# A change to a kernel

A Trainium2 kernel in raw Bass. Each change is traced through the code before it is run; then its result is given, and at the end why.

## The inputs

From the reference program:

~~~python
D_MODEL = 1024
BATCH = 1
SEQ = 256
DEPTH = 1
D_MIX = D_MODEL
ATTN_WIDTH = D_MIX // 2
CONV_WIDTH = D_MIX - ATTN_WIDTH
N_HEADS = 8
HEAD_DIM = ATTN_WIDTH // N_HEADS
CONV_KERNEL = 31
MOBA_BLOCK = 256
MOBA_TOPK = 3
Q_CHUNK = 64
ROPE_THETA = 10000.0
D_FF = -(-8 * D_MODEL // (3 * 256)) * 256
EPS = 1e-6
D_IN = 3 * ATTN_WIDTH + 2 * CONV_WIDTH
DEPTH_2 = 2
CHUNK = 64
Q_BLOCK = 128
N_MIXERS = 2
N_HEADS_2 = 16
HEAD_DIM_2 = 64
D_ATT = N_HEADS_2 * HEAD_DIM_2
SSM_GROUP = 16
D_SSM = D_MODEL
N_GROUPS = D_SSM // SSM_GROUP
STATE = 64
_FF_RAW = -(-8 * D_MODEL // 3)
D_FF_2 = -(-_FF_RAW // 256) * 256
N_FOX = (DEPTH_2 + 1) // 2
N_S5 = DEPTH_2 // 2
DT_MIN = 1e-3
DT_MAX = 1e-1
_drawn_inputs = setup_inputs
def setup_inputs(seed=0):
    out = dict(first_inputs(seed))
    for name, value in second_inputs(seed + 1).items():
        if name != "x":
            out[name + "_2"] = value
    return out
def setup_inputs(seed=0):
    import zlib
    import numpy as np
    out = dict(_drawn_inputs(seed))
    spreads = {}
    factors = {'norm1_g': 3.243,
     'glu_b': 3.31,
     'q_norm_g': 8.0,
     'k_norm_g': 8.0,
     'conv_ln_g': 3.288,
     'conv_ln_b': 3.356,
     'norm2_g': 2.704,
     'fox_q_gain_2': 4.9,
     'fox_k_gain_2': 4.862,
     's5_lam_re_2': 200.0,
     'mix_post_gain_2': 12.055,
     'ffn_pre_gain_2': 7.476,
     'ffn_post_gain_2': 42.208,
     's5_log_dt_2': 54.784,
     's5_lam_im_2': 50.032,
     's5_b_re_2': 64.0,
     's5_b_im_2': 64.0,
     's5_c_re_2': 64.0,
     's5_c_im_2': 64.0}
    for name, (base, spread) in spreads.items():
        noise = np.random.default_rng([zlib.crc32(name.encode()), seed]).standard_normal(out[name].shape)
        drawn = base * np.exp(spread * noise) if base else spread * noise
        out[name] = jnp.asarray(drawn.astype(out[name].dtype))
    for name, factor in factors.items():
        out[name] = (out[name] * factor).astype(out[name].dtype)
    return out
~~~

## The kernel

This version passes the check below. Parts that the changes do not touch are left out, as marked.

~~~python
import math
from contextlib import ExitStack
import numpy as np
import concourse.bass as bass
from concourse import mybir
F32 = mybir.dt.float32
F32R = mybir.dt.float32r
BF16 = mybir.dt.bfloat16
ACT = mybir.ActivationFunctionType
ALU = mybir.AluOpType
AX = mybir.AxisListType
P = 128
TOK = 256
RT = TOK // P
D = 1024
KT = D // P
# ... lines 17 to 29 left out
SC = 16
T = 8
NCH = TOK // T
GB = 4
NBLK = NG // GB
UNIT = 2048
RAW = 4
RING = 2
NEG = -3.0e38
NORMS = ("n1", "q", "k", "ln", "f1", "fp", "blk0", "blk1", "blk2", "blk3", "pm0", "f2", "pf0", "s", "pm1", "f3", "pf1")
NORM_COUNTS = {st: 1 if st in ("q", "k", "ln") or st[:3] == "blk" else RT for st in NORMS}
class Program:
# ... lines 42 to 46 left out
    KINDS = {
        "nat_ready": (("n1", "ao", "f1", "fp", "fo", "f2", "s", "f3"), 2),
        "transposed": (("n1", "ao", "f1", "fp", "fo", "f2", "s", "f3"), 8),
        "high_ready": (("n1", "ao", "f1", "fp", "fo", "f2", "s", "yg", "f3"), 8),
        "act_ready": (("n1", "ao", "f1", "fp", "fo", "f2", "s", "yg", "f3"), 8),
        "squares": (("n1", "f1", "fp", "pm0", "f2", "pf0", "s", "pm1", "f3", "pf1"), 2),
        "head_sums": (("q", "k", "ln", "blk0", "blk1", "blk2", "blk3"), 1),
        "var": (NORMS, NORM_COUNTS), "rstd": (NORMS, NORM_COUNTS),
        "first": (("o1", "f1", "o2", "f2", "o3", "f3"), 1),
        "x_ready": (("f1", "fp", "pm0", "pf0", "pm1", "pf1"), 2),
        "normed": (("pm0", "pf0", "pm1", "pf1"), 2),
        "sq": (("q", "k", "blk0", "blk1", "blk2", "blk3"), 2),
        "silu": (("f1", "f2", "f3"), FP), "prod": (("f1", "f2", "f3"), FP),
        "ghigh": (("f1", "f2", "f3"), FP), "glow": (("f1", "f2", "f3"), FP),
# ... lines 61 to 74 left out
    def sem(self, name):
        shared, _ = self.resolve(name)
        if shared not in self.sems:
            self.sems[shared] = self.ctx.enter_context(self.nc.semaphore(shared))
        return self.sems[shared]
    def past(self, name, value):
        return self.sem(name), self.resolve(name)[1] + value
    def plan_units(self):
# ... lines 83 to 113 left out
        ffn("f1", io["w_gate"][0], io["w_up"][0], io["w_down"][0])
# ... lines 115 to 119 left out
        ffn("f2", io["ffn_w_gate_2"][0], io["ffn_w_up_2"][0], io["ffn_w_down_2"][0])
# ... lines 121 to 123 left out
        ffn("f3", io["ffn_w_gate_2"][1], io["ffn_w_up_2"][1], io["ffn_w_down_2"][1])
    def place(self):
# ... lines 126 to 179 left out
        self.BB1, self.BB2 = pen("BB1", [P, NG, SC]), pen("BB2", [P, NG, SC])
        self.C12 = pen("C12", [P, 2, NG, SC])
        self.C1, self.C2 = self.C12[:, 0], self.C12[:, 1]
        self.F1, self.F2 = pen("F1", [P, NG, T + 1]), pen("F2", [P, NG, T + 1])
        self.G1, self.G2 = pen("G1", [P, NG, T]), pen("G2", [P, NG, T])
        pen = Pen(W0)
        self.rtb = pen("rtb", [P, 2, GB, T, SC])
        self.ob = pen("ob", [P, 2, GB, T + 1, SC])
        self.otmp = pen("otmp", [P, GB, T + 1, SC])
        self.rsb = pen("rsb", [P, 2, GB, P])
        self.ksb = pen("ksb", [P, 2, 2 * P])
        pen = Pen(W0)
        self.Bri = pen("Bri", [P, 2, NG, SC])
        self.btmp = pen("btmp", [P, NG, SC])
        self.AR, self.AI = pen("AR", [P, NG, T + 1]), pen("AI", [P, NG, T + 1])
# ... lines 195 to 238 left out
        self.Uall = pen("Uall", [P, 16, 4, NCH])
# ... lines 240 to 243 left out
        self.uT = self.nat[:].rearrange("p h (t j c) -> p h t j c", t=T, j=4)
        self.TTab = at("TTab", [P, NG, P], F32, R0)
        self.sgT, self.yoT = (at(n, [P, KT, TOK], F32, R0 + 8192 * i) for i, n in enumerate(("sgT", "yoT")))
        self.yoH, self.yoL = (at(n, [P, KT, TOK], F32R, R0 + 8192 * i) for i, n in ((2, "yoH"), (3, "yoL")))
        self.ygT = at("ygT", [P, KT, TOK], F32, self.where["Uall"])
        self.V = at("Vst", [P, NG, NCH], F32, self.where["actH"])
        self.W = at("Wst", [P, NG, NCH], F32, self.where["actL"])
        self.Ur = at("Ur", [P, 16, T, SC], F32, self.where["actL"])
        self.Vc = at("Vc", [P, 16, P], F32, self.where["actL"])
        self.Ysb = at("Ysb", [P, T, 16, SC], F32, self.where["CT"])
        self.ctmp1 = at("ctmp1", [P, NG, 16], F32, self.where["Uall"])
        self.ctmp2 = at("ctmp2", [P, NG, 16], F32, self.where["Uall"] + 4096)
# ... lines 256 to 258 left out
        self.Kd = dr("K_dram", [P, NBLK, 2 * P])
# ... lines 260 to 262 left out
    def load_unit(self, sp, n0, view, it=0):
        n = n0 + 4 * it
        if n0 >= RAW:
            sp.wait_ge(self.lo_done, n - RAW + 1)
        k = view.shape[1]
        dst = self.wraw[:, n0 % RAW, :].rearrange("p (k c) -> p k c", k=k)
        sp.dma_start(dst, view).then_inc(self.landed[n0 % RAW], 16)
# ... lines 270 to 342 left out
    def pe_turn(self, pe, st, banks, n=KT, scaled=True):
        def one(kt, r):
            out = self.tp_spot(kt, banks)[:, r * P:(r + 1) * P]
            cols = slice(kt * P, (kt + 1) * P)
            if scaled:
                return pe.matmul(out, self.x[:, r, cols], self.rdiag[:, r, :], start=True, stop=True)
            return pe.transpose(out, self.nat[:, r, cols], self.ident[:])
        early = len(banks) if scaled else 0
        for r in range(RT):
            pe.wait_ge(*self.past(st + "_nat_ready", r + 1))
            for kt in range(early):
                last = one(kt, r)
                if r == RT - 1:
                    last.then_inc(self.sem(st + "_transposed"), 1)
        for kt in range(early, n):
            if kt >= len(banks):
                pe.wait_ge(*self.past(st + "_act_ready", kt - len(banks) + 1))
            for r in range(RT):
                last = one(kt, r)
            last.then_inc(self.sem(st + "_transposed"), 1)
    def act_turn(self, act, st, banks, n=KT, gain=None):
        for kt in range(n):
            act.wait_ge(*self.past(st + "_transposed", kt + 1))
            g = 1.0 if gain is None else self.vec[:, gain + kt:gain + kt + 1]
            act.activation(self.actH[:, kt, :], self.tp_spot(kt, banks), ACT.Copy, scale=g)\
               .then_inc(self.sem(st + "_high_ready"), 1)
    def dve_turn(self, dve, st, banks, n=KT, gain=None):
        for kt in range(n):
            dve.wait_ge(*self.past(st + "_high_ready", kt + 1))
            hi = self.actH[:, kt, :].bitcast(F32)
            if gain is None:
                i = dve.tensor_tensor(self.actL[:, kt, :], self.tp_spot(kt, banks), hi, ALU.subtract)
            else:
                i = dve.scalar_tensor_tensor(self.actL[:, kt, :], self.tp_spot(kt, banks),
                                             self.vec[:, gain + kt:gain + kt + 1], hi, ALU.mult, ALU.subtract)
            i.then_inc(self.sem(st + "_act_ready"), 1)
    def act_squares(self, act, st, src, r, *ready):
        act.wait_ge(*ready)
        act.activation(self.nat[:, r, :], src, ACT.Square, accum_out=self.ss[:, r:r + 1])\
# ... lines 382 to 404 left out
    def dve_postnorm(self, dve, st, base, gain, gain_ready, gain_value):
        dve.wait_ge(*self.past(gain_ready, gain_value))
        g = gain[:].rearrange("p (a b) -> p a b", a=2)
# ... lines 408 to 425 left out
    def act_pair(self, act, st, n0, a, f0, it=0, f_step=0):
# ... lines 427 to 434 left out
        dst = self.gH[:, bass.ds(2 * f, 2), :] if f_step else self.gH[:, 2 * f:2 * f + 2, :]
        act.activation(dst, self.prod[:].rearrange("p (a b) -> p a b", a=2), ACT.Copy)\
# ... lines 437 to 452 left out
    def over_pairs(self, eng, one, prep=None):
# ... lines 454 to 456 left out
        with eng.Fori(0, (FP - 1) // 2) as it:
# ... lines 458 to 494 left out
    def pool_prep(self, pool, b0, it=0, step=0):
        b = b0 + step * it
        half = b0 // 2 + it if step else b0 // 2
        done = self.sem("prep_pool")
# ... lines 499 to 502 left out
        g = bass.ds(GB * b, GB) if step else slice(GB * b, GB * b + GB)
        def times(out, f, w, n):
            return pool.tensor_tensor(out, f[:, g, :].unsqueeze(3).to_broadcast([P, GB, n, SC]),
                                      w[:, g, :].unsqueeze(2).to_broadcast([P, GB, n, SC]), ALU.mult)
        if b0 > 0:
            pool.wait_ge(done, 6 * b)
        r, o, t = self.rtb[:, s], self.ob[:, s], self.otmp
        times(r, self.G1, self.BB1, T).then_inc(done, 1)
        times(t[:, :, 0:T, :], self.G2, self.BB2, T).then_inc(done, 1)
        pool.wait_ge(done, 6 * b + 2)
        pool.tensor_tensor(r, r, t[:, :, 0:T, :], ALU.add).then_inc(done, 1)
        times(o, self.F1, self.C1, T + 1).then_inc(done, 1)
        pool.wait_ge(done, 6 * b + 3)
        times(t[:], self.F2, self.C2, T + 1).then_inc(done, 1)
        pool.wait_ge(done, 6 * b + 5)
        pool.tensor_tensor(o, o, t[:], ALU.add).then_inc(done, 1)
    def pe_prep(self, pe, a, b0, it=0, step=0):
# ... lines 520 to 525 left out
        for i in range(GB):
# ... lines 527 to 529 left out
        for i in range(GB):
            last = pe.matmul(self.ps[32 * i:32 * i + 32, a + 3, 0:P],
                             self.rtb[:, s, i, T - 2:T, :].rearrange("p t c -> p (t c)"),
                             self.ob[:, s, i, 0:T, :].rearrange("p t c -> p (t c)"), start=True, stop=True)
        last.then_inc(self.sem("prep_kmul"), 1)
    def act_prep(self, act, a, b0, it=0, step=0):
# ... lines 536 to 540 left out
        act.activation(self.rsb[:, s], self.ps[:, a + 2, :].rearrange("p (i c) -> p i c", i=GB), ACT.Copy)\
# ... lines 542 to 546 left out
        g = bass.ds(GB * b, GB) if step else slice(GB * b, GB * b + GB)
        stored = self.sem(f"prep_stored{s}")
        act.dma_start(self.Rd[:, g, :], self.rsb[:, s]).then_inc(stored, 16)
        act.dma_start(self.Kd[:, bass.ds(b, 1) if step else slice(b, b + 1), :], self.ksb[:, s:s + 1])\
           .then_inc(stored, 16)
        act.dma_start(self.Od[:, g, :].rearrange("p g (t c) -> p g t c", c=SC),
                      self.ob[:, s, :, 1:T + 1, :]).then_inc(stored, 16)
# ... lines 554 to 621 left out
    def pe_heads(self, pe, st, src, heads, ready, value, banks, first_fill):
        pe.wait_ge(*self.past(ready, value))
        w = src.shape[-1]
        for f in range((heads[1] - heads[0]) // 2):
# ... lines 626 to 628 left out
            for i in range(2):
                for r in range(RT):
                    c = (2 * i + r) * P
                    last = pe.transpose(self.ps[0:w, banks[n % 2], c:c + P], src[:, r, heads[0] + 2 * f + i, :],
                                        self.ident[:])
            last.then_inc(self.sem(st + "_heads_in"), 1)
    def act_heads(self, act, st, dst, heads, banks, first_fill):
        w = dst.shape[0]
        for f in range((heads[1] - heads[0]) // 2):
# ... lines 638 to 640 left out
            act.activation(dst[:, h:h + 2, :], self.ps[0:w, banks[n % 2], :].rearrange("p (h t) -> p h t", h=2),
                           ACT.Copy).then_inc(self.sem(st + "_heads_out"), 1)
class Chain:
    def __init__(self, eng, sem):
        self.eng, self.sem, self.n = eng, sem, 0
# ... lines 646 to 649 left out
    def wait(self, n=None):
        self.eng.wait_ge(self.sem, self.n if n is None else n)
# ... lines 652 to 750 left out
def pool_s5_inputs(m, c, pool):
    s = m.small
    pool.wait_ge(*m.past("b_in", 16))
    z = [s[n][:].unsqueeze(2).to_broadcast([P, NG, SC]) for n in ("zr", "zi")]
# ... lines 755 to 759 left out
def pool_s5_powers(m, c, pool):
    powers(c, pool, m.AR, m.AI, (m.small["ar"][:], m.small["ai"][:]), m.atmp, m.atmp2, T + 1)
    pool.memset(m.zero1[:], 0.0).then_inc(m.sem("powers"), 1)
def s5_power_tables(m):
    up, dn = slice(0, 64), slice(64, 128)
    rev = slice(T - 1, None, -1)
    parts = []
    for out, top, sign_t, bottom, sign_b, ks in (
            (m.F1, m.AR, 1.0, m.AI, -1.0, slice(0, T + 1)), (m.F2, m.AI, -1.0, m.AR, -1.0, slice(0, T + 1)),
# ... lines 769 to 771 left out
def pool_s5_phases(m, c, pool):
# ... lines 773 to 775 left out
    while n < T:
# ... lines 777 to 779 left out
        c.step(pool.tensor_tensor(t[3], mg, mg, ALU.mult))
        c.wait()
        c.step(pool.tensor_tensor(cr, t[0], t[1], ALU.subtract))
        c.step(pool.tensor_scalar(ci, t[2], 2.0, None, ALU.mult))
        c.step(pool.tensor_copy(mg, t[3]))
        c.wait()
        n *= 2
    powers(c, pool, m.CT, m.ST, (cr, ci), m.ctmp1, m.ctmp2, NCH)
    c(pool.tensor_scalar(m.ST[64:128, :, :], m.ST[64:128, :, :], -1.0, None, ALU.mult))
    c.step(pool.memset(m.D0[:, :, 0:1], 0.0))
    c.step(pool.tensor_copy(m.D0[:, :, 1:NCH], mg.unsqueeze(2).to_broadcast([P, NG, NCH - 1])))
# ... lines 791 to 796 stand in the diff
def build(nc, io, out):
    with ExitStack() as ctx:
        m = Program(nc, ctx, io)
        sem, ps, first = m.sem, m.ps, m.first
        nmax, rsum, rinv = m.nmax, m.rsum, m.rinv
        block = ctx.enter_context(nc.Block())
        X_IN = io["x"][0]
        @block.sync
        def _(sp):
            for r in range(RT):
                sp.dma_start(m.x[:, r, :], X_IN[r * P:(r + 1) * P, :]).then_inc(sem(f"x_in{r}"), 16)
            def ffn(st, wg, wu):
                n = first[st + ".up"]
                def pair(n0, c, it):
                    for i, w in enumerate((wg, wu)):
                        v = w[:, bass.ds(c, 256)] if it is not None else w[:, c:c + 256]
                        m.load_unit(sp, n0 + i, v.rearrange("(k p) c -> p k c", p=P), 0 if it is None else it)
                pair(n, 0, None)
                with sp.Fori(0, (FP - 1) // 2) as it:
                    for j in range(2):
                        pair(n + 2 + 2 * j, 256 * (1 + j) + 512 * it, it)
                return n + 2 * FP
            n = 0
            starts = {first["f1.up"]: ("f1", io["w_gate"][0], io["w_up"][0]),
                      first["f2.up"]: ("f2", io["ffn_w_gate_2"][0], io["ffn_w_up_2"][0]),
                      first["f3.up"]: ("f3", io["ffn_w_gate_2"][1], io["ffn_w_up_2"][1])}
            while n < len(m.units):
                if n in starts:
                    n = ffn(*starts[n])
# ... lines 826 to 835 stand in the diff
                sp.wait_ge(*m.past("pf1_x_ready", r + 1))
                sp.dma_start(out[0, r * P:(r + 1) * P, :], m.x[:, r, :]).then_inc(sem("stored"), 16)
            sp.wait_ge(*m.past("stored", 16 * RT))
        @block.gpsimd
        def _(pool):
            c = pool_constants(m, pool)
            m.pool_rstd(pool, "n1", D, "n1_squares")
            pool.wait_ge(*m.past("qk_in", 16 * 2))
            for i in (0, 2):
                c(pool.tensor_scalar(m.qkg[:, i, :], m.qkg[:, i, :], HD ** -0.5, None, ALU.mult))
            for i in range(2):
# ... lines 847 to 860 left out
            def conv(k0, k1):
                acc = m.cacc[:, 2, :]
                for k in range(k0, k1):
                    w = m.taps[:, 4 * k + 2:4 * k + 3].to_broadcast([P, TOK])
                    src, out = m.hpad[:, 2, k:k + TOK], acc if k == 0 else m.ctmp[:]
                    c(pool.tensor_tensor(out, src, w, ALU.mult))
# ... lines 867 to 881 left out
            m.pool_rstd(pool, "f1", D, "f1_squares")
# ... lines 883 to 893 left out
            m.pool_rstd(pool, "fp", D, "fp_squares")
# ... lines 895 to 905 left out
            m.pool_rstd(pool, "f2", D, "f2_squares")
# ... lines 907 to 911 left out
                g = slice(16 * j, 16 * j + 16)
                pool.tensor_tensor(m.V[:, g, :], m.V[:, g, :], m.CT[:, g, :], ALU.mult).then_inc(sem("vc"), 1)
            for j in range(4):
                pool.wait_ge(*m.past("zs_done", j + 1))
                g = slice(16 * j, 16 * j + 16)
                pool.tensor_tensor(m.W[:, g, :], m.W[:, g, :], m.CT[:, g, :], ALU.mult).then_inc(sem("zc"), 1)
            m.pool_rstd(pool, "pm1", D, "pm1_squares")
            m.pool_rstd(pool, "f3", D, "f3_squares")
            m.pool_rstd(pool, "pf1", D, "pf1_squares")
        @block.tensor
        def _(pe):
# ... lines 923 to 929 stand in the diff
                if name == "v":
                    pe.wait_ge(*m.past("glu", 4))
                for h in range(2):
                    m.mm_half_k(pe, first[name] + h, banks, h)
            m.pe_heads(pe, "a1", m.qn[:].rearrange("p r (h d) -> p r h d", d=HD), (0, H1), "q_ready", 2, (2, 3), 0)
            m.pe_heads(pe, "a1", m.kn[:].rearrange("p r (h d) -> p r h d", d=HD), (0, H1), "k_ready", 2, (2, 3),
                       H1 // 2)
            pe.wait_ge(*m.past("a1_heads_out", H1))
            pe.wait_ge(*m.past("v_out", 2))
            def conv_and_norm(i):
                h, part = divmod(i, 3)
# ... lines 941 to 959 left out
                                             start=(j == 0), stop=(j == 3))
                    last.then_inc(sem("ln_second"), 1)
            m.pe_attention(pe, "a1", (0, H1), m.qt, m.kt1, m.vn, m.p1, m.pt1, (4, 5), (6, 7),
                           lambda r, h: ps[:, r, h * HD:(h + 1) * HD], conv_and_norm)
            m.pe_turn(pe, "ao", (0, 1, 2), n=4, scaled=False)
            n = first["o1"]
            ao = (("ao_act_ready", 1),)
            m.mm_k_pair(pe, n, 4, m.actH, m.actL, 0, KT, ao)
            pe.wait_ge(*m.past("ln_diag", 2))
            pe.matmul(ps[:, 3, 0:TOK], m.ones[:], m.diag[:], start=True, stop=True).then_inc(sem("ln_spread"), 1)
            m.mm_k_pair(pe, n + 1, 4, m.actH, m.actL, 2, KT, (("ao_act_ready", 3),))
# ... lines 971 to 980 stand in the diff
                for k in range(KT):
                    xh, xl = m.actH[:, k, r * P:(r + 1) * P], m.actL[:, k, r * P:(r + 1) * P]
                    o = ps[:, 0, H2 * r:H2 * r + H2]
                    pe.matmul(o, xh, m.wfH[:, k, :], start=(k == 0), stop=False)
                    pe.matmul(o, xh, m.wfL[:, k, :], start=False, stop=False)
                    last = pe.matmul(o, xl, m.wfH[:, k, :], start=False, stop=(k == KT - 1))
            last.then_inc(sem("f_done"), 1)
            n = first["fox"]
            for i, banks in enumerate(((4, 5), (6, 7), (4, 5))):
                if i == 2:
                    pe.wait_ge(*m.past("fox_out", 2))
# ... lines 992 to 1018 left out
                if i % 3 == 2:
                    return
                i = i // 3 * 2 + i % 3
                if i == 0:
                    pe.wait_ge(*m.past("half_out", 2))
                if i == 8:
                    pe.wait_ge(*m.past("fox_out", 14))
                m.mm_quarter(pe, n + 12 + i // 4, (4, 5), i // 4 % 2, i % 4)
            m.pe_attention(pe, "a2", (8, 16), m.qt2, m.kt2, m.va, m.p2, m.pt2, (0, 1), (2, 3),
                           lambda r, h: ps[:, 6 + r, (h - 8) * HD:(h - 7) * HD], others_b)
            m.pe_turn(pe, "fo", (0, 1, 2, 3), scaled=False)
            for i in range(4):
# ... lines 1031 to 1040 stand in the diff
            pe.wait_ge(*m.past("ut_d", 2))
            for h in range(2):
                for t in range(T):
                    i = T * h + t
                    last = pe.transpose(ps[:, 4 + i // 4, (i % 4) * P:(i % 4 + 1) * P],
                                        m.uT[:, h, t, :, :].rearrange("p j c -> p (j c)"), idn[:])
                    if i % 4 == 3:
                        last.then_inc(sem("u_chunked"), 1)
            for q in range(16):
                if q % 8 == 0:
                    pe.wait_ge(*m.past("ur_a", q // 8 + 1))
                    pe.wait_ge(*m.past("ur_d", q // 8 + 1))
# ... lines 1053 to 1059 left out
            for q in range(16):
                for j in range(4):
                    last = pe.matmul(ps[32 * j:32 * j + 32, 4 + q // 4, (q % 4) * P:(q % 4 + 1) * P],
                                     m.Uall[:, q, j, :], m.RTab[:, 16 * j + q, :], start=True, stop=True)
# ... lines 1064 to 1066 left out
                if q % 4 == 0:
                    pe.wait_ge(*m.past("vc_a" if q % 8 == 0 else "vc_d", q // 8 + 1))
                last = pe.transpose(ps[:, q // 4, (q % 4) * P:(q % 4 + 1) * P], m.Vc[:, q, :], idn[:])
                if q % 4 == 3:
                    last.then_inc(sem("v_turned"), 1)
            def swap(j, src, bank, ready, value, done):
                pe.wait_ge(*m.past(ready, value))
                pe.matmul(ps[:, bank, :], m.swap[:],
                          src[:, 16 * j:16 * j + 16, :].rearrange("p g c -> p (g c)"), start=True, stop=True)\
                  .then_inc(sem(done), 1)
            pe.wait_ge(*m.past("vo_a", 2))
            for j in range(4):
# ... lines 1079 to 1088 stand in the diff
                    last = pe.matmul(o, m.X33[:, 16 * j + q, 0:NCH], m.OTab[:, 16 * j + q, :], start=False, stop=True)
                if q % 4 == 3:
                    last.then_inc(sem("y_done"), 1)
            for h in range(2):
                pe.wait_ge(*m.past("y_out_a", h + 1))
                pe.wait_ge(*m.past("y_out_d", h + 1))
                for t in range(T):
                    i = T * h + t
                    last = pe.transpose(ps[:, 4 + i // 4, (i % 4) * P:(i % 4 + 1) * P],
                                        m.Ysb[:, t, 8 * h:8 * h + 8, :].rearrange("p q c -> p (q c)"), idn[:])
                last.then_inc(sem("y_turned"), 1)
            for i in range(4):
                m.mm_features(pe, first["glu"] + i, i, ready="yg_act_ready" if i == 0 else None,
                              order=Y_ORDER)
            for i in range(4):
# ... lines 1104 to 1110 stand in the diff
            s5 = {k: v[:] for k, v in m.small.items()}
            for t, name in ((m.vectors, "vectors"), (m.lamdt, "lamdt")):
                act.dma_start(t[:], io[name]).then_inc(sem(name + "_in"), 16)
            for r in range(RT):
# ... lines 1115 to 1121 stand in the diff
            act.dma_start(m.rope[:], io["rope"]).then_inc(sem("qk_in"), 16)
            act.dma_start(m.Bri[:], io["s5_b"]).then_inc(sem("b_in"), 16)
            act.dma_start(m.C12[:], io["s5_c"]).then_inc(sem("c_in"), 16)
            act.wait_ge(*m.past("lamdt_in", 16))
            act.activation(s5["dt"], s5["ldt"], ACT.Exp).then_inc(sem("dt"), 1)
            m.split_high(act, 2)
            m.split_high(act, 3)
            m.split_high(act, 4)
            for j in range(4):
                act.wait_ge(m.used, first["u"] + 3 + j // 2)
                act.activation(m.csig[:, j, :], ps[:, 2 + j // 2, (j % 2) * TOK:(j % 2 + 1) * TOK], ACT.Sigmoid,
                               bias=m.vec[:, GLUB + 4 + j:GLUB + 5 + j]).then_inc(sem("sig"), 1)
# ... lines 1134 to 1178 left out
            m.act_turn(act, "ao", (0, 1, 2), n=4)
            act.wait_ge(*m.past("powers", 1))
            for out, src, sign in s5_power_tables(m)[:4]:
                act.activation(out, src, ACT.Copy, scale=sign).then_inc(sem("tables_a"), 1)
            m.split_high(act, 12)
            act.wait_ge(*m.past("ln_second", 1))
            act.wait_ge(*m.past("ln_normed", 1))
            def cv_high(j):
                act.wait_ge(*m.past("cv_silu", j + 1))
                act.activation(m.actH[:, 4 + j, :], m.csq[:, j, :], ACT.Copy).then_inc(sem("cv_high"), 1)
            for j in range(4):
                act.activation(m.csq[:, j, :], m.cacc[:, j, :], ACT.Silu, scale=m.vec[:, LNG + j:LNG + j + 1],
                               bias=m.vec[:, LNB + j:LNB + j + 1]).then_inc(sem("cv_silu"), 1)
                if j > 0:
                    cv_high(j - 1)
            cv_high(3)
            m.split_high(act, 13)
# ... lines 1196 to 1202 stand in the diff
                m.act_squares(act, "fp", m.x[:, r, :], r, *m.past("fp_x_ready", r + 1))
            for i in range(2):
                act.wait_ge(*m.past(f"prep_stored{i}", 48 * (NBLK // 2) + 1))
            act.dma_start(m.wf[:], io["fox_w_in_2"][0][:, 4 * D:4 * D + H2].rearrange("(k p) c -> p k c", p=P))\
               .then_inc(sem("wf_in"), 16)
# ... lines 1208 to 1214 stand in the diff
            act.wait_ge(*m.past("f_abs", 1))
            act.activation(m.fl[:, 2], m.fl[:, 1], ACT.Exp, scale=-1.0).then_inc(sem("f_exp"), 1)
            act.wait_ge(*m.past("f_exp", 1))
            act.activation(m.fl[:, 3], m.fl[:, 2], ACT.Ln, bias=1.0).then_inc(sem("f_ln"), 1)
            n = first["fox"]
            def block_out(i, banks):
                act.wait_ge(m.used, n + 2 * i + 2)
                half = i // 3 if i < 6 else i - 6
                for r in range(RT):
                    b = ps[:, banks[r], :]
                    if i < 6 and i % 3 < 2:
# ... lines 1226 to 1228 left out
                    else:
                        f, dst = (ACT.Copy, m.va) if i < 6 else (ACT.Sigmoid, m.ga)
                        act.activation(dst[:, r, 512 * half:512 * half + 512], b, f).then_inc(sem("fox_out"), 1)
# ... lines 1232 to 1251 left out
                for j in units_done(h):
                    if j % 2 == 1:
                        block_out(j // 2, (6, 7) if h < 8 else (4, 5))
                        block_squares(j // 2)
                    m.split_high(act, n + j + 2)
                if h == 7:
                    m.act_heads(act, "a2", m.kt2, (8, 16), (2, 3), 8)
                    m.act_heads(act, "a2", m.qt2, (8, 16), (2, 3), 12)
            m.act_turn(act, "fo", (0, 1, 2, 3))
            n = first["o2"]
            for i in range(3):
# ... lines 1263 to 1269 stand in the diff
            m.act_norms(act, "pf0", "s", 0, "f2_first", n)
            act.dma_start(m.RTab[:], m.Rd).then_inc(sem("r_in"), 16)
# ... lines 1272 to 1278 stand in the diff
                   .then_inc(sem("yo_high"), 1)
            m.split_high(act, n + 1)
            for i in range(4):
                if i % 2 == 0:
                    act.wait_ge(m.used, n + i + 1)
                    act.activation(m.uT[:, :, :, i, :], ps[:, i, :].rearrange("p (h c t) -> p h t c", h=2, t=T),
                                   ACT.Copy).then_inc(sem("ut_a"), 1)
                if i < 3:
                    m.split_high(act, n + 2 + i)
            for h in range(2):
                act.wait_ge(*m.past("u_chunked", 2 * h + 1))
# ... lines 1290 to 1292 left out
            for b in range(2):
                act.wait_ge(*m.past("u_turned", b + 1))
                act.activation(m.Uall[:, 4 * b:4 * b + 4, :, :],
                               ps[:, b, :].rearrange("p (q j c) -> p q j c", q=4, j=4), ACT.Copy)\
                   .then_inc(sem("u_out_a"), 1)
            for b in (0, 2):
                act.wait_ge(*m.past("v_done", b + 1))
                act.activation(m.Vc[:, 4 * b:4 * b + 4, :], ps[:, 4 + b, :].rearrange("p (q s) -> p q s", q=4),
                               ACT.Copy).then_inc(sem("vc_a"), 1)
            for b in (0, 2):
                act.wait_ge(*m.past("v_turned", b + 1))
# ... lines 1304 to 1309 stand in the diff
                act.activation(m.Ysb[:, :, 4 * b:4 * b + 4, :].rearrange("p t q c -> p q t c"),
                               ps[:, b, :].rearrange("p (q t c) -> p q t c", q=4, t=T), ACT.Copy)\
                   .then_inc(sem("y_out_a"), 1)
            for i, kt in enumerate(Y_ORDER + (None,)):
                if kt is not None:
                    act.wait_ge(*m.past("y_sum", i + 1))
                    act.activation(m.ygT[:, kt, :], m.ygT[:, kt, :], ACT.Gelu_apprx_tanh).then_inc(sem("gelu"), 1)
                if i > 0:
                    act.wait_ge(*m.past("gelu", i))
                    act.activation(m.actH[:, Y_ORDER[i - 1], :], m.ygT[:, Y_ORDER[i - 1], :], ACT.Copy)\
                       .then_inc(sem("yg_high_ready"), 1)
            n = first["glu"]
            for i in range(4):
                act.wait_ge(m.used, n + i + 1)
                act.activation(m.sgT[:, 2 * i:2 * i + 2, :], ps[:, i, :].rearrange("p (k t) -> p k t", k=2), ACT.Sigmoid)\
                   .then_inc(sem("glu_sig"), 1)
                m.split_high(act, n + 2 + i)
                if i > 0:
                    yo_high(i - 1)
            yo_high(3)
            n = first["o3"]
# ... lines 1331 to 1337 stand in the diff
        @block.vector
        def _(dve):
            c = Chain(dve, sem("dve_chain"))
            s5 = {k: v[:] for k, v in m.small.items()}
# ... lines 1342 to 1348 stand in the diff
                dve.wait_ge(*m.past("sig", j + 1))
                dve.scalar_tensor_tensor(m.hpad[:, j, TAPS - 1:], ps[:, j // 2, (j % 2) * TOK:(j % 2 + 1) * TOK],
                                         m.vec[:, GLUB + j:GLUB + j + 1], m.csig[:, j, :], ALU.add, ALU.mult)\
                   .then_inc(sem("glu"), 1)
            m.split_low(dve, 5)
            dve.wait_ge(*m.past("angle", 1))
            dve.scalar_tensor_tensor(s5["ab"], s5["thr"], -1.0, s5["thr"], ALU.mult, ALU.max)\
               .then_inc(sem("abs_angle"), 1)
            taps_left = [(k, j) for k in range(TAPS) for j in range(2)]
            steps = {}
            def conv(count):
                for _ in range(min(count, len(taps_left))):
                    k, j = taps_left.pop(0)
                    w = m.taps[:, 4 * k + j:4 * k + j + 1]
                    src = m.hpad[:, j, k:k + TOK]
                    if k == 0:
                        if j == 0:
                            dve.wait_ge(*m.past("glu", 4))
                        i = dve.tensor_scalar(m.cacc[:, j, :], src, w, m.vec[:, DWB + j:DWB + j + 1], ALU.mult, ALU.add)
                    else:
                        c.wait(steps[j])
                        i = dve.scalar_tensor_tensor(m.cacc[:, j, :], src, w, m.cacc[:, j, :], ALU.mult, ALU.add)
# ... lines 1371 to 1436 left out
            m.dve_turn(dve, "ao", (0, 1, 2), n=4)
# ... lines 1438 to 1442 left out
            for out, src, sign in s5_power_tables(m)[4:]:
                dve.tensor_scalar(out, src, sign, None, ALU.mult).then_inc(sem("tables_d"), 1)
# ... lines 1445 to 1447 left out
            m.split_low(dve, 12)
            for j in range(4):
                dve.wait_ge(*m.past("cv_high", j + 1))
                dve.tensor_tensor(m.actL[:, 4 + j, :], m.csq[:, j, :], m.actH[:, 4 + j, :].bitcast(F32),
                                  ALU.subtract).then_inc(sem("conv_low"), 1)
            m.split_low(dve, 13)
            m.split_low(dve, 14)
            def residual(st, base, first, used):
                for r in range(RT):
                    dve.wait_ge(*(m.past(first, 1) if r == 0 else (m.used, used)))
                    xr = m.x[:, r, :].rearrange("p (a b) -> p a b", a=2)
# ... lines 1459 to 1471 stand in the diff
            dve.wait_ge(*m.past("f_done", 1))
            dve.wait_ge(*m.past("fb_in", 16))
            c(dve.tensor_tensor(m.fl[:, 0], ps[:, 0, 0:2 * H2].rearrange("p (r h) -> p r h", r=2),
                                m.fb[:].unsqueeze(1).to_broadcast([P, RT, H2]), ALU.add))
            dve.scalar_tensor_tensor(m.fl[:, 1], m.fl[:, 0], -1.0, m.fl[:, 0], ALU.mult, ALU.max)\
               .then_inc(sem("f_abs"), 1)
            dve.wait_ge(*m.past("f_ln", 1))
            dve.scalar_tensor_tensor(m.fl[:, 1], m.fl[:, 0], 0.0, m.fl[:, 3], ALU.min, ALU.subtract)\
               .then_inc(sem("logf"), 1)
            def head_sums(blk):
                st = f"blk{blk}"
# ... lines 1483 to 1525 left out
            def half_out(half, banks, done):
# ... lines 1527 to 1529 left out
                for r in range(RT):
                    dve.tensor_tensor(m.nat[:, r, 64 * h0:64 * h0 + 512].rearrange("p (h d) -> p h d", d=HD),
                                      ps[:, banks[r], :].rearrange("p (h d) -> p h d", d=HD),
                                      rinv[:, r, h0:h0 + 8].unsqueeze(2).to_broadcast([P, 8, HD]), ALU.mult)\
                       .then_inc(sem(done), 1)
            second = False
            m.dve_attention(dve, "a2", (0, 8), m.pt2, nmax, (0, 1), (2, 3), others)
            half_out(0, (4, 5), "half_out")
            second = True
            m.dve_attention(dve, "a2", (8, 16), m.pt2, nmax, (0, 1), (2, 3), others)
            half_out(1, (6, 7), "half_out")
            dve.wait_ge(*m.past("fox_out", 16))
            for r in range(RT):
                dve.wait_ge(*m.past("half_out", 3 + r))
# ... lines 1544 to 1564 stand in the diff
                    dve.wait_ge(m.used, n + i + 1)
                    dve.tensor_copy(m.uT[:, :, :, i, :], ps[:, i, :].rearrange("p (h c t) -> p h t c", h=2, t=T))\
                       .then_inc(sem("ut_d"), 1)
                if i < 3:
                    m.split_low(dve, n + 2 + i)
            for h in range(2):
                dve.wait_ge(*m.past("u_chunked", 2 * h + 2))
                dve.tensor_copy(m.Ur[:, 8 * h:8 * h + 8, 4:8, :].rearrange("p q t c -> p t q c"),
                                ps[:, 5 + 2 * h, :].rearrange("p (t q c) -> p t q c", t=4, q=8))\
                   .then_inc(sem("ur_d"), 1)
            for b in range(2, 4):
                dve.wait_ge(*m.past("u_turned", b + 1))
                dve.tensor_copy(m.Uall[:, 4 * b:4 * b + 4, :, :],
# ... lines 1578 to 1606 left out
            for b in (1, 3):
                dve.wait_ge(*m.past("y_done", b + 1))
                dve.tensor_copy(m.Ysb[:, :, 4 * b:4 * b + 4, :].rearrange("p t q c -> p q t c"),
                                ps[:, b, :].rearrange("p (q t c) -> p q t c", q=4, t=T)).then_inc(sem("y_out_d"), 1)
# ... lines 1611 to 1615 left out
            for i, kt in enumerate(Y_ORDER):
# ... lines 1617 to 1619 left out
                dve.scalar_tensor_tensor(m.ygT[:, kt, :].rearrange("p (c t) -> p t c", t=T), m.uT[:, h, :, j, :],
# ... lines 1621 to 1631 left out
            n = first["glu"]
            for i in range(4):
                dve.wait_ge(*m.past("glu_sig", i + 1))
                t = slice(2 * i, 2 * i + 2)
                dve.tensor_tensor(m.yoT[:, t, :], m.ygT[:, t, :], m.sgT[:, t, :], ALU.mult).then_inc(sem("gated"), 1)
                m.split_low(dve, n + 2 + i)
                if i > 0:
                    yo_low(i - 1)
            yo_low(3)
            n = first["o3"]
            for i in range(1, 4):
# ... lines 1643 to 1649 stand in the diff
BIG = ["x", "w_in", "w_out", "w_gate", "w_up", "w_down", "fox_w_in_2", "fox_b_f_2", "fox_w_out_2", "s5_w_in_2",
       "s5_w_glu_2", "s5_w_out_2", "mix_post_gain_2", "ffn_post_gain_2", "ffn_w_gate_2", "ffn_w_up_2",
       "ffn_w_down_2"]
def rope_table():
    pos = np.arange(TOK, dtype=np.float32)
    inv = np.float32(10000.0) ** (-np.arange(0, HD, 2, dtype=np.float32) / np.float32(HD))
    ang = pos[:, None] * inv[None, :]
    cos, sin = np.cos(ang), np.sin(ang)
    table = np.stack([np.concatenate([cos, cos], 1), np.concatenate([-sin, sin], 1)], 1).astype(np.float32)
    return table.reshape(RT, P, 2, HD).transpose(1, 0, 2, 3)
def lay_out(inputs):
    a = {name: np.asarray(inputs[name]) for name in inputs}
    pieces = lambda v: v.reshape(-1, P).T
# ... lines 1663 to 1669 left out
    arrays["lamdt"] = np.stack([twice(a["s5_lam_re_2"][0].T), twice(a["s5_lam_im_2"][0].T),
# ... lines 1671 to 1688 left out
~~~

## The check

Each version is built for the chip and then run in the instruction-level simulator with its race detector on. The run must end, and the outputs must be finite and agree with the reference within bounds. A version can fail by a data race, a semaphore race, a deadlock, NaN or inf, wrong values, a read of memory that it has not written, or a refusal by the build. The simulator fills memory that was never written with NaN and refuses most reads of bytes that still belong to an earlier tile.

## Change 1, to the kernel above

~~~diff
--- before.py
+++ after.py
@@ -791,6 +791,11 @@
     c.wait()
     pool.memset(m.zero1[:], 0.0).then_inc(m.sem("phases"), 1)
 N1, N2, MIXPRE, FFNPRE, GLUB, DWB, LNG, LNB, SKIP = 0, 8, 16, 32, 48, 56, 60, 64, 68
+def load_kernels(m, eng, quad, done):
+    src = m.Kd.rearrange("(i h c) (j q) w -> h q c j i w", h=2, i=GB, q=4)[1, quad]
+    for t in range(T):
+        dst = m.TTab[SC * t:SC * t + SC].rearrange("c (j q i) w -> q c j i w", j=4, q=4)[quad]
+        eng.dma_start(dst, src[:, :, :, P - SC * t:2 * P - SC * t]).then_inc(m.sem(done), 16)
 def units_done(h):
     done = lambda h: 6 + 3 * h // 4 if h <= 8 else 12 + (h - 8) // 2
     return range(done(h), done(h + 1))
@@ -826,10 +831,8 @@
                 else:
                     if n == first["o3"] + 1:
                         sp.wait_ge(*m.past("v_done", 4))
-                        for t in range(T):
-                            sp.dma_start(m.TTab[SC * t:SC * t + SC].rearrange("c (b i) w -> c b i w", i=GB),
-                                         m.Kd.rearrange("(i h c) b w -> h c b i w", i=GB, h=2)[
-                                             1, :, :, :, P - SC * t:2 * P - SC * t]).then_inc(sem("t_in"), 16)
+                        for q in range(2):
+                            load_kernels(m, sp, q, "t_in_sp")
                     m.load_unit(sp, n, m.units[n][0])
                     n += 1
             for r in range(RT):
@@ -923,7 +926,7 @@
             idn = m.ident
             pe.wait_ge(*m.past("consts", 1))
             m.keep_warm(pe, 7, 8)
-            m.pe_turn(pe, "n1", (4, 5, 6, 7))
+            m.pe_turn(pe, "n1", (4, 5, 6, 7, 2, 3))
             for i in range(4):
                 m.mm_features(pe, first["u"] + i, i, ready="n1_act_ready" if i == 0 else None)
             for name, banks in (("q", (4, 5)), ("k", (6, 7)), ("v", (0, 1))):
@@ -971,10 +974,10 @@
             m.mm_k_pair(pe, n + 2, 4, m.actH, m.actL, 4, KT, (("conv_low", 1),))
             m.mm_k_pair(pe, n + 3, 4, m.actH, m.actL, 6, KT, (("conv_low", 3),), first="o1_first")
             m.keep_warm(pe, 3, 8)
-            m.pe_turn(pe, "f1", (0, 1, 2, 3))
+            m.pe_turn(pe, "f1", (0, 1, 2, 3, 6, 7))
             m.pe_ffn(pe, "f1", 4, prep=True)
             m.keep_warm(pe, 4)
-            m.pe_turn(pe, "fp", (0, 1, 2, 3))
+            m.pe_turn(pe, "fp", (0, 1, 2, 3, 4, 5))
             pe.wait_ge(*m.past("fp_act_ready", KT))
             pe.wait_ge(*m.past("wf_split", 2))
             for r in range(RT):
@@ -1031,10 +1034,10 @@
                 m.mm_k_pair(pe, first["o2"] + i, 4, m.actH, m.actL, 2 * i, KT,
                             (("fo_act_ready", 2 * i + 1),), first="o2_first" if i == 3 else None)
             m.keep_warm(pe, 3)
-            m.pe_turn(pe, "f2", (0, 1, 2, 3))
+            m.pe_turn(pe, "f2", (0, 1, 2, 3, 6, 7))
             m.pe_ffn(pe, "f2", 4)
             m.keep_warm(pe, 7)
-            m.pe_turn(pe, "s", (4, 5, 6, 7))
+            m.pe_turn(pe, "s", (4, 5, 6, 7, 2, 3))
             for i in range(4):
                 m.mm_features(pe, first["s"] + i, i, ready="s_act_ready" if i == 0 else None)
             pe.wait_ge(*m.past("ut_a", 2))
@@ -1079,10 +1082,11 @@
                 swap(j, m.V, 4 + j, "vo_d", 2, "vs_done")
             for j in range(4):
                 swap(j, m.W, j, "scanned", j + 1, "zs_done")
-            pe.wait_ge(*m.past("t_in", 16 * T))
             pe.wait_ge(*m.past("o_in", 16))
             pe.wait_ge(*m.past("states", 4))
             for q in range(16):
+                if q % 4 == 0:
+                    pe.wait_ge(*m.past("t_in_sp" if q < 8 else "t_in_act", 16 * T * (q // 4 % 2 + 1)))
                 for j in range(4):
                     o = ps[32 * j:32 * j + 32, q // 4, (q % 4) * P:(q % 4 + 1) * P]
                     pe.matmul(o, m.Uall[:, q, j, :], m.TTab[:, 16 * j + q, :], start=True, stop=False)
@@ -1104,7 +1108,7 @@
                 m.mm_k_pair(pe, first["o3"] + i, 4, m.yoH, m.yoL, 2 * i, KT, (("yo_low", i + 1),), step=0,
                             first="o3_first" if i == 3 else None)
             m.keep_warm(pe, 3)
-            m.pe_turn(pe, "f3", (0, 1, 2, 3))
+            m.pe_turn(pe, "f3", (0, 1, 2, 3, 6, 7))
             m.pe_ffn(pe, "f3", 4)
         @block.scalar
         def _(act):
@@ -1115,7 +1119,7 @@
                 m.act_squares(act, "n1", m.x[:, r, :], r, *m.past(f"x_in{r}", 16))
             m.split_high(act, 0)
             act.wait_ge(*m.past("vectors_in", 16))
-            m.act_turn(act, "n1", (4, 5, 6, 7), gain=N1)
+            m.act_turn(act, "n1", (4, 5, 6, 7, 2, 3), gain=N1)
             m.split_high(act, 1)
             act.dma_start(m.qkg[:].rearrange("p a d -> p (a d)"), io["head_gains"].to_broadcast([P, 4 * HD]))\
                .then_inc(sem("qk_in"), 16)
@@ -1196,7 +1200,7 @@
             m.split_high(act, 14)
             for r in range(RT):
                 m.act_squares(act, "f1", m.x[:, r, :], r, *m.past("f1_x_ready", r + 1))
-            m.act_turn(act, "f1", (0, 1, 2, 3), gain=N2)
+            m.act_turn(act, "f1", (0, 1, 2, 3, 6, 7), gain=N2)
             m.split_high(act, 15)
             m.act_ffn(act, "f1", 4, prep=True)
             for r in range(RT):
@@ -1208,7 +1212,7 @@
             act.dma_start(m.fb[:], io["fox_b_f_2"].to_broadcast([P, H2])).then_inc(sem("fb_in"), 16)
             act.dma_start(m.gb[0][:], io["mix_post_gain_2"][0:1, :].to_broadcast([P, D])).then_inc(sem("gain0_in"), 16)
             act.dma_start(m.gb[1][:], io["ffn_post_gain_2"][0:1, :].to_broadcast([P, D])).then_inc(sem("gain1_in"), 16)
-            m.act_turn(act, "fp", (0, 1, 2, 3), gain=MIXPRE)
+            m.act_turn(act, "fp", (0, 1, 2, 3, 4, 5), gain=MIXPRE)
             act.wait_ge(*m.past("wf_in", 16))
             act.activation(m.wfH[:], m.wf[:], ACT.Copy).then_inc(sem("wf_high"), 1)
             m.split_high(act, first["fox"] + 1)
@@ -1263,7 +1267,7 @@
                 m.split_high(act, n + 2 + i)
             m.act_norms(act, "pm0", "f2", 4, "o2_first", n + 4)
             act.dma_start(m.gb[0][:], io["mix_post_gain_2"][1:2, :].to_broadcast([P, D])).then_inc(sem("gain0_in"), 16)
-            m.act_turn(act, "f2", (0, 1, 2, 3), gain=FFNPRE)
+            m.act_turn(act, "f2", (0, 1, 2, 3, 6, 7), gain=FFNPRE)
             m.split_high(act, n + 5)
             m.act_ffn(act, "f2", 4)
             n = first["s"]
@@ -1272,7 +1276,7 @@
             act.dma_start(m.OTab[:], m.Od).then_inc(sem("o_in"), 16)
             act.wait_ge(*m.past("pf0_normed", 2))
             act.dma_start(m.gb[1][:], io["ffn_post_gain_2"][1:2, :].to_broadcast([P, D])).then_inc(sem("gain1_in"), 16)
-            m.act_turn(act, "s", (4, 5, 6, 7), gain=MIXPRE + 8)
+            m.act_turn(act, "s", (4, 5, 6, 7, 2, 3), gain=MIXPRE + 8)
             def yo_high(i):
                 act.wait_ge(*m.past("gated", i + 1))
                 act.activation(m.yoH[:, 2 * i:2 * i + 2, :], m.yoT[:, 2 * i:2 * i + 2, :], ACT.Copy)\
@@ -1304,6 +1308,8 @@
                 act.activation(m.V[:].rearrange("p (j q) c -> p q j c", j=4)[:, 4 * b:4 * b + 4],
                                ps[:, b, :].rearrange("p (q j c) -> p q j c", q=4, j=4), ACT.Copy)\
                    .then_inc(sem("vo_a"), 1)
+            for q in range(2, 4):
+                load_kernels(m, act, q, "t_in_act")
             m.split_high(act, n + 5)
             for b in (0, 2):
                 act.wait_ge(*m.past("y_done", b + 1))
@@ -1331,7 +1337,7 @@
             for i in range(1, 4):
                 m.split_high(act, n + 1 + i)
             m.act_norms(act, "pm1", "f3", 4, "o3_first", n + 4)
-            m.act_turn(act, "f3", (0, 1, 2, 3), gain=FFNPRE + 8)
+            m.act_turn(act, "f3", (0, 1, 2, 3, 6, 7), gain=FFNPRE + 8)
             m.split_high(act, n + 5)
             m.act_ffn(act, "f3", 4)
             m.act_norms(act, "pf1", None, 0, "f3_first", len(m.units))
@@ -1342,7 +1348,7 @@
             m.dve_scale(dve, "n1")
             m.split_low(dve, 0)
             dve.wait_ge(*m.past("vectors_in", 16))
-            m.dve_turn(dve, "n1", (4, 5, 6, 7), gain=N1)
+            m.dve_turn(dve, "n1", (4, 5, 6, 7, 2, 3), gain=N1)
             for i in range(1, 5):
                 m.split_low(dve, i)
             for j in range(4):
@@ -1459,13 +1465,13 @@
                     dve.tensor_tensor(xr, xr, m.acc_row(base, r), ALU.add).then_inc(sem(st + "_x_ready"), 1)
             residual("f1", 4, "o1_first", m.first["o1"] + 4)
             m.dve_scale(dve, "f1")
-            m.dve_turn(dve, "f1", (0, 1, 2, 3), gain=N2)
+            m.dve_turn(dve, "f1", (0, 1, 2, 3, 6, 7), gain=N2)
             m.split_low(dve, 15)
             m.dve_ffn(dve, "f1", 4)
             n = first["fox"]
             residual("fp", 0, "f1_first", n)
             m.dve_scale(dve, "fp")
-            m.dve_turn(dve, "fp", (0, 1, 2, 3), gain=MIXPRE)
+            m.dve_turn(dve, "fp", (0, 1, 2, 3, 4, 5), gain=MIXPRE)
             dve.wait_ge(*m.past("wf_high", 1))
             dve.tensor_tensor(m.wfL[:], m.wf[:], m.wfH[:].bitcast(F32), ALU.subtract).then_inc(sem("wf_split"), 2)
             m.split_low(dve, n + 1)
@@ -1544,21 +1550,21 @@
                 dve.wait_ge(*m.past("fo_gated", r + 1))
                 t = m.nat[:, r, 512:D]
                 dve.tensor_tensor(t, t, m.ga[:, r, 512:D], ALU.mult).then_inc(sem("fo_nat_ready"), 1)
+            m.dve_turn(dve, "fo", (0, 1, 2, 3))
             for j in units_done(15):
                 m.split_low(dve, n + j + 2)
-            m.dve_turn(dve, "fo", (0, 1, 2, 3))
             n = first["o2"]
             for i in range(3):
                 m.split_low(dve, n + 2 + i)
             m.dve_postnorm(dve, "pm0", 4, m.gb[0], "gain0_in", 16)
             m.dve_scale(dve, "f2")
-            m.dve_turn(dve, "f2", (0, 1, 2, 3), gain=FFNPRE)
+            m.dve_turn(dve, "f2", (0, 1, 2, 3, 6, 7), gain=FFNPRE)
             m.split_low(dve, n + 5)
             m.dve_ffn(dve, "f2", 4)
             m.dve_postnorm(dve, "pf0", 0, m.gb[1], "gain1_in", 16)
             n = first["s"]
             m.dve_scale(dve, "s")
-            m.dve_turn(dve, "s", (4, 5, 6, 7), gain=MIXPRE + 8)
+            m.dve_turn(dve, "s", (4, 5, 6, 7, 2, 3), gain=MIXPRE + 8)
             m.split_low(dve, n + 1)
             for i in range(4):
                 if i % 2 == 1:
@@ -1643,7 +1649,7 @@
                 m.split_low(dve, n + 1 + i)
             m.dve_postnorm(dve, "pm1", 4, m.gb[0], "gain0_in", 32)
             m.dve_scale(dve, "f3")
-            m.dve_turn(dve, "f3", (0, 1, 2, 3), gain=FFNPRE + 8)
+            m.dve_turn(dve, "f3", (0, 1, 2, 3, 6, 7), gain=FFNPRE + 8)
             m.split_low(dve, n + 5)
             m.dve_ffn(dve, "f3", 4)
             m.dve_postnorm(dve, "pf1", 0, m.gb[1], "gain1_in", 32)
~~~

### Trace

1. The hunks, in order.
 - New `load_kernels`: eight DMAs per quad, `Kd` (DRAM) to `TTab`.
 - SP: its eight whole-table loads on `t_in` become quads 0 and 1 on `t_in_sp`.
 - PE turns: `n1` and `s` add banks 2, 3; `f1`, `f2`, `f3` add 6, 7; `fp` adds 4, 5.
 - PE output loop: one wait `t_in >= 128` becomes four waits on `t_in_sp` and `t_in_act`, at q = 0, 4, 8, 12.
 - ACT: the same bank tuples; quads 2 and 3 on `t_in_act` after the `vo_a` copies.
 - DVE: the same bank tuples; `dve_turn(dve, "fo", ...)` moves ahead of the `units_done(15)` split.

2. Shapes in `load_kernels`. `Kd` is [128, 16, 256]. With h=2, i=4 it gives c=16; (j q) gives 4 by 4. `[1, quad]` leaves [c 16, j 4, i 4, w 256], and the w slice is 128 wide: t=0 gives 128:256, t=4 gives 64:192, t=7 gives 16:144. The destination `TTab[16t:16t+16]` is [16, 64, 128]; (j q i) gives i=4, so `[quad]` leaves [16, 4, 4, 128]. These match. Group g = 16j+4q+i and block b = 4j+q, so g = 4b+i, the old mapping. The destination partition remains the leading remaining dimension. The eight t values cover partitions 0 to 127.

3. Which quad does PE need? It reads `m.TTab[:, 16 * j + q, :]`. For q=0..3 that is quad 0, q=4..7 quad 1, q=8..11 quad 2, q=12..15 quad 3. The name selection `q < 8` agrees with the two issuers. All bytes are written by a DMA of the right name.

4. May ACT overwrite R0 when it issues its loads? SP waits `v_done >= 4`. ACT has waited `v_turned` up to b+1 = 3. Those transposes follow all sixteen v matmul groups in PE program order, and the Trainium skill's TensorE page says matmuls complete in program order. All `RTab` reads are therefore over. `Kd` itself was written through ACT DMAs whose `prep_stored` semaphores ACT waited on before the `fp` part. This closes.

5. Turns with six banks: are the counts equal? In `pe_turn` scaled, `early = 6`. For r=0 and r=1, kt=0..5 write six banks; on r=1 each increments `transposed`, giving 6. Then kt=6 waits `act_ready >= 1` and kt=7 waits `>= 2`, reusing banks[0] and banks[1]. Total is 8, as in KINDS. `tp_spot` is left out, but the wait `kt - len(banks) + 1` fits a modulo. ACT and DVE receive the same tuple for all six stages.

6. Are the added banks free on entry? For `f1`, `residual("f1", 4, ...)` reads banks from 4, plausibly 6 and 7 for r=1. DVE runs both residual rows before `dve_scale`, which supplies `f1_nat_ready`; PE waits for that before even the r=0 writes. `f2` and `f3` have `dve_postnorm` first, again with base 4. For `fp`, banks 4 and 5 held FFN pair results consumed before the last down product; `keep_warm(pe, 4)` is on PE itself. `s` adds 2 and 3 after `dve_postnorm("pf0", 0)`. For `n1` nothing earlier in the printed lines uses 2 or 3.

7. Are they free on exit? After `n1` and `s`, `mm_features` i=0 takes bank 0 with the `act_ready` waits, so i=2 and 3 reach banks 2 and 3 after all eight reads. The `fp` result goes through `fp_act_ready >= KT`, before fox uses 4 and 5. For `f1`, the pair starts at a=4 while prep uses a+2 and a+3, that is 6 and 7. The body of `pe_ffn` is left out; prep after a first pair that consumes all eight K tiles would be safe. Nothing printed contradicts that.

8. Does the moved `fo` turn deadlock? done(15) = 12+7//2 = 15 and done(16) = 16, so the split concerns j=15, unit n+17, the second `o2` unit. PE needs that low half only after its `fo` turn and after unit `o2`+0. ACT issues `split_high` for it before `act_turn("fo")`, so `fo_high_ready` still comes. DVE turns first, then splits in unchanged unit order. No cycle is visible.

9. The new waits by number. SP runs `for q in range(2): load_kernels(m, sp, q, "t_in_sp")`. That is 16 DMAs, each `.then_inc(m.sem(done), 16)`, with no wait between quad 0 and quad 1. The final value is 256. PE waits 16 * 8 * (0+1) = 128 at q=0 and 16 * 8 * 2 = 256 at q=4. ACT is the same: 128 at q=8, 256 at q=12.

10. Can 128 be reached without quad 0 being complete? The semaphore receives increments from all 16 DMAs in flight. The Trainium skill's DMA page says that completion is not FIFO per issuing engine, and that two DMAs in flight sharing one semaphore can let a wait pass early, because a later DMA's engine completions fill the count. Example: seven quad-0 DMAs give 112, the eighth has given 8 and is still writing on its other engines, a quad-1 DMA's early engine completions give 8; the sum is 128. PE then passes and reads `TTab[:, 16*j+0, :]` with partitions of one t still unwritten.

11. Does another printed wait close this? Between the issue and q=0 PE waits on `o_in` and `states`, among others; none of these waits counts SP's table DMAs. SP does not wait between its quads, nor does ACT between its own. The old wait was 16*T = 128 out of 128, the full total, so only one set of increments could satisfy it. The other DMA names take a full count or a semaphore per slot: `x_in{r}`, `landed[n0 % RAW]`, `prep_stored{s}`. For q=4 and q=12, 256 is the full total and is sound.

12. Weighing. Bank reuse, shapes and the moved turn hold on the printed lines. The partial waits at q=0 and q=8 can be met by different increments on any schedule, since their DMAs are issued back to back. The early read of `TTab` is the same fault seen as data, but the detector should name the ambiguous wait first. The remaining doubt is whether the detector takes same-queue DMAs as ordered. The forecast is a semaphore race on `t_in_sp`.

Verdict before the run: it fails with a semaphore race (chance of passing: 23 in 100).

### Result

The version was refused by the build.

~~~text
AssertionError: Cannot rearrange SBTensorHandle or PSumTensorHandle across different partitions
  line 1692, in kernel: build(nc, io, out)
  line 809, in build: @block.sync
  line 835, in _: load_kernels(m, sp, q, "t_in_sp")
  line 797, in load_kernels: dst = m.TTab[SC * t:SC * t + SC].rearrange("c (j q i) w -> q c j i w", j=4, q=4)[quad]
~~~

## Trying a fix

The message refuses the `dst` line of `load_kernels`, reached from `load_kernels(m, sp, q, "t_in_sp")`. `TTab` lies in SBUF and its slice has the partitions as dim `c`. The pattern `-> q c j i w` puts the free dim `q` in front, and the refusal comes before `[quad]` removes it, so step 2's remark about the remaining dimension does not help. A repair must keep `c` first; indexing `q` second gives the same [16, 4, 4, 128]. `Kd` is in DRAM, so its pattern may stay. Steps 10 and 11 hold as well: at q = 0 and q = 8 PE waits for 128 of 256 on a semaphore which both quads increment with no order between them. One semaphore per quad makes each wait count its full 128 and keeps the four staged waits; a wait in SP and ACT between quads would instead serialize the loads.

~~~diff
--- before.py
+++ after.py
@@ -795,5 +795,5 @@
     src = m.Kd.rearrange("(i h c) (j q) w -> h q c j i w", h=2, i=GB, q=4)[1, quad]
     for t in range(T):
-        dst = m.TTab[SC * t:SC * t + SC].rearrange("c (j q i) w -> q c j i w", j=4, q=4)[quad]
+        dst = m.TTab[SC * t:SC * t + SC].rearrange("c (j q i) w -> c q j i w", j=4, q=4)[:, quad]
         eng.dma_start(dst, src[:, :, :, P - SC * t:2 * P - SC * t]).then_inc(m.sem(done), 16)
 def units_done(h):
@@ -833,5 +833,5 @@
                         sp.wait_ge(*m.past("v_done", 4))
                         for q in range(2):
-                            load_kernels(m, sp, q, "t_in_sp")
+                            load_kernels(m, sp, q, f"t_in{q}")
                     m.load_unit(sp, n, m.units[n][0])
                     n += 1
@@ -1087,5 +1087,5 @@
             for q in range(16):
                 if q % 4 == 0:
-                    pe.wait_ge(*m.past("t_in_sp" if q < 8 else "t_in_act", 16 * T * (q // 4 % 2 + 1)))
+                    pe.wait_ge(*m.past(f"t_in{q // 4}", 16 * T))
                 for j in range(4):
                     o = ps[32 * j:32 * j + 32, q // 4, (q % 4) * P:(q % 4 + 1) * P]
@@ -1310,5 +1310,5 @@
                    .then_inc(sem("vo_a"), 1)
             for q in range(2, 4):
-                load_kernels(m, act, q, "t_in_act")
+                load_kernels(m, act, q, f"t_in{q}")
             m.split_high(act, n + 5)
             for b in (0, 2):
~~~

With `c` leading, the view never moves the partition dim, and both DMA sides are [16, 4, 4, 128]. Each of `t_in0` to `t_in3` receives exactly eight increments of 16, all counted by its one wait for 128, so no uncounted increment remains. Two more semaphores are allocated than in the failing version, and the name lookup is left out. The six-bank turns were hidden by the refusal and could still show a race in the left-out bodies; the printed waits speak against it. Chance of passing: 76 in 100.

The patched version was refused by the build.

~~~text
ValueError: Unable to balance aps with more than 3 dims for APs TTab_164 and K_dram with shapes [16, 4, 4, 128] and [64, 4, 1, 128]; aps [[8192, 16], [2048, 4], [128, 4], [1, 128]] and [[1024, 64], [131072, 4], [1, 1], [1, 128]]
  line 1692, in kernel: build(nc, io, out)
  line 809, in build: @block.sync
  line 835, in _: load_kernels(m, sp, q, f"t_in{q}")
  line 798, in load_kernels: eng.dma_start(dst, src[:, :, :, P - SC * t:2 * P - SC * t]).then_inc(m.sem(done), 16)
~~~

### A second try, on top of the first

The first fault is gone: the view passes, and the build now stops one line later, at the `dma_start`, at a fault that the first one hid. The `TTab` side is [16, 4, 4, 128] with steps 8192, 2048, 128, 1. In `K_dram` c steps 16 * 256 = 4096 and j steps 4 * 256 = 1024, so c and j fold into [1024, 64], beside i at 131072. The partitions of `TTab` are not folded in the message, and matching the sides needs c, j, i and w separately, beyond the three dims named. The change's choice of one quad set this off: the j blocks are no longer adjacent in `TTab`. A repair has to remove one dim. One DMA per j does so and leaves i and w contiguous in `TTab`. Each quad then has 4 * T DMAs, so its wait must count 512.

~~~diff
--- before.py
+++ after.py
@@ -793,8 +793,10 @@
 N1, N2, MIXPRE, FFNPRE, GLUB, DWB, LNG, LNB, SKIP = 0, 8, 16, 32, 48, 56, 60, 64, 68
 def load_kernels(m, eng, quad, done):
-    src = m.Kd.rearrange("(i h c) (j q) w -> h q c j i w", h=2, i=GB, q=4)[1, quad]
+    src = m.Kd.rearrange("(i h c) b w -> h c b i w", i=GB, h=2)
     for t in range(T):
-        dst = m.TTab[SC * t:SC * t + SC].rearrange("c (j q i) w -> c q j i w", j=4, q=4)[:, quad]
-        eng.dma_start(dst, src[:, :, :, P - SC * t:2 * P - SC * t]).then_inc(m.sem(done), 16)
+        for j in range(4):
+            b = 4 * j + quad
+            dst = m.TTab[SC * t:SC * t + SC, GB * b:GB * b + GB, :]
+            eng.dma_start(dst, src[1, :, b, :, P - SC * t:2 * P - SC * t]).then_inc(m.sem(done), 16)
 def units_done(h):
     done = lambda h: 6 + 3 * h // 4 if h <= 8 else 12 + (h - 8) // 2
@@ -1087,5 +1089,5 @@
             for q in range(16):
                 if q % 4 == 0:
-                    pe.wait_ge(*m.past(f"t_in{q // 4}", 16 * T))
+                    pe.wait_ge(*m.past(f"t_in{q // 4}", 16 * T * 4))
                 for j in range(4):
                     o = ps[32 * j:32 * j + 32, q // 4, (q % 4) * P:(q % 4 + 1) * P]
~~~

Each transfer is now [16, 4, 128] on both sides, three dims, even if i and w fold to 512 in `TTab`. Block b = 4j + quad covers groups 4b to 4b + 3, so the mapping and the bytes are unchanged. Each quad semaphore ends at 16 * 8 * 4 = 512, the full total that PE awaits, so no early pass is possible. The risks are the larger count of DMAs and a race in the six-bank turns that neither build has yet reached. Chance of passing: 80 in 100.

The patched version passed the check.

The run confirms that the build accepts the three-dim transfers and that the simulator finds no race or wrong value; the patched version was not run on a chip. It cures both refusals for the check. The second try's reason, that matching the sides needs c, j, i and w separately, holds for the `TTab` side alone: on the `K_dram` side c and j are folded. What the message shows is a `TTab` side of four dims, although its i and w are contiguous. The semaphore per quad was never tested alone, so the race that it removes is not shown by a run. Given up are the eight DMAs per quad: 32 smaller ones replace them, 128 instead of 32 in all. The printed lines show no other place to mend.

## Why change 1 failed

The first deciding rule comes from the message: a rearranged view of a raw Bass SBUF tensor (an `SBTensorHandle`) may not move its partition dimension, even if a later index would bring it back to the front. The Trainium skill's SBUF page gives the background, since an operand takes its partitions from dim 0 alone, and its DMA page applies the same to SBUF-side DMA patterns. `Kd` lies in DRAM, so its view may reorder freely.

The second run adds a rule of the builder: it could not balance the two sides of a DMA where a side needs more than three dims to match the other. Here `TTab` needs four, its contiguous i and w being kept apart to match `K_dram`'s run of 128, while `K_dram` folds to 64, 4 and 128 beside a dim of size 1. Equal shapes before folding are not enough. How the builder folds and balances is not printed; this reading is inferred from the message and from the versions that passed.

Before the change, `"c (b i) w -> c b i w"` kept both rules. It left `c` first, and because it took all blocks of a partition, `b`, `i` and `w` were one contiguous run in `TTab`, so that side folds to two dims and the `Kd` side, where c and b fold, to three. Taking one quad leaves gaps between the blocks, and `j` then stays a dim of its own beside `c`, with `i` and `w` kept apart to match `K_dram`'s run of 128.

On a chip. The build refuses this version, so no program exists and nothing reaches a chip.

The trace in hindsight. Step 2 went wrong at "The destination partition remains the leading remaining dimension." It judged the view after `[quad]` and assumed that the intermediate view could be formed. The printed views of SBUF tensors keep the partition first, for example `"p (j q) c -> p q j c"`, and beside them the new pattern stands out. Its "These match" compared shapes only and did not ask how many dims each side needs once its adjacent dims are folded and the two sides are matched. The sizes, the w slices and the group mapping in that step recount correctly.

Steps 9 to 11 named a further fault in the waits at q = 0 and q = 8. An increment that a wait does not count is safe when it is ordered after the wait or after the increments that the wait counted; quad 1's and quad 3's were ordered after neither. No run reached it in its unpatched form. In the patched version each of `t_in0` to `t_in3` is awaited at its full total.

Step 12 ranked that race first, although a refusal by the build precedes any race.

To carry over. When a change adds a `rearrange` on an SBUF or PSUM tensor, for a DMA or for an engine, check that the partition dimension stays in dim 0 of the rearranged pattern itself, before any index is applied. For a DMA, then fold the contiguous dims on each side, split the longer last run to match the other side's (here 512 into 4 by 128) and count what each side needs: where the folded sides differ and one then needs more than three dims, expect the builder to refuse the transfer, even if the shapes were equal before folding.
